# A change to a kernel

A Trainium2 kernel in Tile for eight cores. Each change is traced through the code before it is run; then its result is given, and at the end why.

## The inputs

From the reference program:

~~~python
D_MODEL = 1024
BATCH = 1
SEQ = 512
DEPTH = 2
ATT_HEADS = 8
ATT_HEAD_DIM = 64
ATT_ROPE_DIM = ATT_HEAD_DIM // 4
ATT_ROPE_THETA = 500000.0
DILATED_GROUPS = ((128, 1), (512, 4), (2048, 16))
RET_HEADS = 8
RET_QK_DIM = 64
RET_V_DIM = 2 * RET_QK_DIM
RET_THETA = 10000.0
RET_CHUNK = 128
D_FF = 4 * D_MODEL
PLE_DIM = 256
NORM_EPS = 1e-6
GN_EPS = 1e-5
MASK_VALUE = -1e30
ATT_W = ATT_HEADS * ATT_HEAD_DIM
RET_QK_W = RET_HEADS * RET_QK_DIM
RET_V_W = RET_HEADS * RET_V_DIM
IN_SPLITS = (ATT_W, ATT_W, ATT_W, RET_QK_W, RET_QK_W, RET_V_W, RET_V_W, D_MODEL, D_MODEL)
IN_WIDTH = sum(IN_SPLITS)
kernel_name = "hybrid_dilated_attn_retention_block"
_drawn_inputs = setup_float32
def setup_float32(seed: int = 0) -> dict:
    key = jax.random.key(0)
    ks = jax.random.split(key, 16)
    def dense(k, shape, fan_in):
        return jax.random.normal(k, shape, jnp.float32) * (fan_in ** -0.5)
    def gain(k):
        return 1.0 + 0.05 * jax.random.normal(k, (DEPTH, D_MODEL), jnp.float32)
    expo = 5.0 + jnp.arange(RET_HEADS, dtype=jnp.float32)
    base_logit = jnp.log(jnp.exp2(expo) - 1.0)
    ret_decay_logit = base_logit[None, None, :] + 0.1 * jax.random.normal(ks[10], (DEPTH, 2, RET_HEADS), jnp.float32)
    return {
        "x": jax.random.normal(ks[0], (BATCH, SEQ, D_MODEL), jnp.float32),
        "p": jax.random.normal(ks[1], (DEPTH, BATCH, SEQ, PLE_DIM), jnp.float32),
        "w_in": dense(ks[2], (DEPTH, D_MODEL, IN_WIDTH), D_MODEL),
        "w_att_out": dense(ks[3], (DEPTH, ATT_W, D_MODEL), ATT_W),
        "w_ret_out": dense(ks[4], (DEPTH, RET_V_W, D_MODEL), RET_V_W),
        "w_out": dense(ks[5], (DEPTH, D_MODEL, D_MODEL), D_MODEL),
        "w_mlp_up": dense(ks[6], (DEPTH, D_MODEL, D_FF), D_MODEL),
        "w_mlp_down": dense(ks[7], (DEPTH, D_FF, D_MODEL), D_FF),
        "w_ple_gate": dense(ks[8], (DEPTH, D_MODEL, D_MODEL), D_MODEL),
        "w_ple_proj": dense(ks[9], (DEPTH, PLE_DIM, D_MODEL), PLE_DIM),
        "ret_decay_logit": ret_decay_logit,
        "norm_mix_pre": gain(ks[11]),
        "norm_mix_post": gain(ks[12]),
        "norm_mlp_pre": gain(ks[13]),
        "norm_mlp_post": gain(ks[14]),
        "norm_ple": gain(ks[15]),
    }
def setup_float32(seed=0):
    import zlib
    import numpy as np
    out = dict(_drawn_inputs(seed))
    spreads = {}
    factors = {}
    for name, (base, spread) in spreads.items():
        noise = np.random.default_rng([zlib.crc32(name.encode()), seed]).standard_normal(out[name].shape)
        drawn = base * np.exp(spread * noise) if base else spread * noise
        out[name] = __import__('jax').numpy.asarray(drawn.astype(out[name].dtype))
    for name, factor in factors.items():
        out[name] = (out[name] * factor).astype(out[name].dtype)
    return out
def setup_inputs():
    return {k: jnp.asarray(v).astype(jnp.bfloat16) for k, v in setup_float32(0).items()}
~~~

## The kernel

This version passes the check below. Parts that the changes do not touch are left out, as marked.

~~~python
import numpy as np
import ml_dtypes
from concourse import mybir
import concourse.bass as bass
AF = mybir.ActivationFunctionType
ALU = mybir.AluOpType
BF = mybir.dt.bfloat16
F32 = mybir.dt.float32
AX = ("core_a", "core_b", "hbm")
NEPS, GEPS = 1e-6, 1e-5
L, S, D = 2, 512, 1024
def input_shard_spec():
# ... lines 13 to 19 left out
def _tables():
    pos = np.arange(S).reshape(8, 2, 32).transpose(1, 0, 2).reshape(-1).astype(np.float64)
    cosA = np.ones((128, S))
    sinA = np.zeros((128, S))
    perm = np.zeros((128, 128))
    for rows, rot, theta in (((0, 64), 16, 500000.0), ((64, 128), 64, 10000.0)):
        half = rot // 2
        inv = np.float32(theta) ** (-np.arange(half, dtype=np.float32) * np.float32(2.0) / np.float32(rot))
        for i in range(half):
            ang = (pos.astype(np.float32) * inv[i]).astype(np.float64)
            a, b = rows[0] + i, rows[0] + i + half
            cosA[a], cosA[b] = np.cos(ang), np.cos(ang)
            sinA[a], sinA[b] = -np.sin(ang), np.sin(ang)
            perm[a, b] = perm[b, a] = 1.0
    for q in range(128):
        if perm[q].sum() == 0:
            perm[q, q] = 1.0
    sc_q = np.ones((128, 1))
    sc_q[:64] = 0.125
    sc_k = np.ones((128, 1))
    sc_k[64:] = 0.125
    tau = np.arange(128) + 32 * (np.arange(128) // 32)
    g, c, r = np.meshgrid(np.arange(3) - 1, np.arange(12) - 4, np.arange(32), indexing="ij")
# ... lines 43 to 56 stand in the diff
    V, A, T, PO = nc.vector, nc.scalar, nc.tensor, nc.gpsimd
    out = outs[0]
    tb_, tf_ = _tables()
    dbf = nc.inline_tensor(tb_, name="ctab_bf")
    dff = nc.inline_tensor(tf_, name="ctab_f")
    pid = nc.sync.partition_id()
    from contextlib import ExitStack
    with ExitStack() as es:
        cp = es.enter_context(tc.sbuf_pool(name="consts", bufs=1))
        wp = es.enter_context(tc.sbuf_pool(name="w", bufs=1))
        ap = es.enter_context(tc.sbuf_pool(name="act", bufs=1))
        sp = es.enter_context(tc.sbuf_pool(name="small", bufs=2))
        pf = es.enter_context(tc.psum_pool(name="pf", bufs=5))
        pt = es.enter_context(tc.psum_pool(name="pt", bufs=2))
        pk = es.enter_context(tc.psum_pool(name="pk", bufs=1))
        ET = mybir.EngineType
        es.enter_context(tc.manual_schedule(engines={ET.PE, ET.Activation, ET.DVE, ET.SP, ET.Pool}))
        def load(o, i, eng=None):
            (eng or nc.sync).dma_start(out=o, in_=i)
        GR = range(2)
# ... lines 77 to 98 stand in the diff
        wz = cp.tile([128, 384], BF, name="wz")
        V.memset(wz[:], 0.0)
        m2 = cp.tile([128, 128], F32, name="m2")
        m4 = cp.tile([128, 128], F32, name="m4")
        mt = cp.tile([128, 128], F32, name="mt")
        def add_diag(o, a, b):
            V.tensor_scalar(out=mt[:], in0=itab[:], scalar1=o, scalar2=1.0 / D, op0=ALU.is_equal, op1=ALU.mult)
            V.tensor_tensor(out=a[:], in0=b[:], in1=mt[:], op=ALU.add)
        V.tensor_scalar(out=m2[:], in0=itab[:], scalar1=128.0, scalar2=1.0 / D, op0=ALU.is_equal, op1=ALU.mult)
        add_diag(64.0, m2, m2)
        add_diag(192.0, m2, m2)
        gate_t = cp.tile([1, 32], BF, name="gate_t")
        misc = pk.tile([128, 512], F32, name="misc")
        cnt = {"gate": 0, "stat": 0}
        def gate(t):
            i = cnt["gate"]
            cnt["gate"] += 1
            load(gate_t[0:1, i:i + 1], t)
        def warm(n):
            for _ in range(n):
                T.matmul(misc[:, 128:512], lhsT=wz[:, 0:128], rhs=wz[:], start=True, stop=True)
# ... lines 120 to 127 stand in the diff
               (3584, 128, 256), (4608, 256, 384))
        def win_tile():
            return wp.tile([128, 8, 832], BF, name="win", tag="win")
        def load_win(w, l, lo, hi):
            src = ins["w_in"][l]
            for base, wd, dst in WIN[lo:hi]:
                load(w[:, :, dst:dst + wd], src[:, bass.ds(pid * wd + base, wd)].rearrange("(k p) n -> p k n", p=128))
        def load_big(l, key, nm, kt, n, ch, order=None, new=True):
# ... lines 136 to 138 left out
            src = ins[nm][l].rearrange("(k p) n -> p k n", p=128)
            for k in (order or range(0, kt, ch)):
                load(w[:, k:k + ch, :], src[:, k:k + ch, :])
        gh = wp.tile([128, 512], BF, name="gh", tag="gh")
        for hf in range(2):
# ... lines 144 to 149 stand in the diff
            return full()[:, 0:256]
        def means(s, n=1, m=None):
# ... lines 152 to 166 stand in the diff
            PO.tensor_tensor(out=r[:, 0:n], in0=x, in1=nhalf[:, 0:n], op=ALU.pow)
            return r
        def plus_eps(ps, n=1):
            x = small("rx", 2)
            V.tensor_scalar(out=x[:, 0:n], in0=ps, scalar1=NEPS, scalar2=None, op0=ALU.add)
            return x[:, 0:n]
        KO = (0, 2, 4, 6, 1, 3, 5, 7)
        JS = (slice(0, 128), slice(128, 256))
        def transpose_u(u, uT, j, eng):
            tp = pt.tile([128, 4, 32], BF, name="tp", tag="tp")
            T.transpose(tp[:].rearrange("p q r -> p (q r)"), u[:, JS[j]], ident)
            if eng is A:
                A.copy(out=uT[:, j], in_=tp[:])
            else:
                V.tensor_copy(out=uT[:, j], in_=tp[:])
        def utiles():
            return sp.tile([128, 256], BF, name="u", tag="u", bufs=4), sp.tile([128, 2, 4, 32], BF, name="uT", tag="uT", bufs=4)
        def views(uT):
            return [uT[:, j, q] for j in range(2) for q in range(4)]
        def gather2(srcs, dsts):
            with tc.collective(replica_groups=G, shared_outs=[d[:] for d in dsts], sems=len(dsts)) as cc:
                incs = []
                for s, t, d in zip(cc.sems, srcs, dsts):
                    incs.append(cc.remote_dma_broadcast_einops(d[:], t, remote_sem=s, repeat="R p f -> S p R f"))
                for s, d, i in zip(cc.sems, dsts, incs):
                    cc.wait_inc(s, i, acquire=[d[:]])
        class Exchange:
            def __init__(self, dsts):
                self.cm = tc.collective(replica_groups=G, shared_outs=[d[:] for d in dsts], sems=len(dsts))
                self.cc = self.cm.__enter__()
                self.i = 0
            def send(self, dst, src, **pattern):
                s = self.cc.sems[self.i]
                self.i += 1
                inc = self.cc.remote_dma_broadcast_einops(dst, src, remote_sem=s, **pattern)
                self.cc.wait_inc(s, inc, acquire=[dst])
            def close(self):
                self.cm.__exit__(None, None, None)
# ... lines 205 to 210 left out
        def row_mm(ps, lts, w, kks, order):
            for kk in kks:
                for q in range(4):
                    T.matmul(ps[32 * q:32 * q + 32, 0:256], lhsT=lts[kk], rhs=w[:, order[kk], 256 * q:256 * q + 256],
                             start=kk == 0, stop=kk == 7, tile_position=(0, 32 * q))
        def scaled_u(h, r, gain):
            u, uT = utiles()
            for j in range(2):
                V.scalar_tensor_tensor(out=u[:, JS[j]], in0=h[:, JS[j]], scalar=r, in1=gain[:, JS[j]], op0=ALU.mult, op1=ALU.mult)
            return u, uT
        warm(9)
        ssx = small("ss")
        xj = sp.tile([128, 512], BF, name="xj", tag="pe")
        A.activation(out=xj[:], in_=xh[:], func=AF.Square, accum_out=ssx[:])
        lg = cp.tile([128, 4], F32, name="lg")
        t0 = cp.tile([128, 4], F32, name="lg0")
        t1 = cp.tile([128, 4], F32, name="lg1")
        V.tensor_copy(out=lg[:], in_=dl[:])
# ... lines 229 to 234 stand in the diff
        xu = sp.tile([128, 512], BF, name="xu", tag="pe")
        xT = [ap.tile([128, 2, 64], BF, name=f"xT{i}", tag=("qT", "kT", "va", "vr")[i]) for i in range(4)]
        for a, b in ((0, 128), (128, 256), (256, 512)):
            V.scalar_tensor_tensor(out=xu[:, a:b], in0=xh[:, a:b], scalar=rx[:, 0:1], in1=gh[:, a:b], op0=ALU.mult, op1=ALU.mult)
        for i in range(4):
            tp = pt.tile([128, 2, 64], BF, name="tp", tag="tp")
            T.transpose(tp[:].rearrange("p h r -> p (h r)"), xu[:, i * 128:i * 128 + 128], ident)
            if i % 2:
# ... lines 243 to 263 stand in the diff
        def decay(l):
            e = cp.tile([128, 800], F32, name=f"E{l}", tag="E")
            V.tensor_scalar(out=e[:], in0=dtab[:], scalar1=nlg[:, 2 * l + 1:2 * l + 2], scalar2=None, op0=ALU.mult)
            V.scalar_tensor_tensor(out=e[:], in0=dtab[:], scalar=lg[:, 2 * l:2 * l + 1], in1=e[:], op0=ALU.mult, op1=ALU.min)
            A.activation(out=e[:], in_=e[:], func=AF.Exp)
            return e
        def dist(tab, b):
            o = 288 - 256 * (b % 2) - 32 * (b // 2)
            return tab[:, o:o + 512].rearrange("p (c g r) -> p g c r", g=2, r=32)
# ... lines 273 to 281 stand in the diff
            return {
                "win": win, "ps": {}, "ko": ko,
                "x": [sp.tile([128, 512], BF, name="rp_x", tag="rp_x") for _ in range(2)],
                "qk": [ap.tile([128, 512], BF, name=nm, tag=nm) for nm in ("qT", "kT")],
# ... lines 286 to 290 left out
        def gs(g):
            return slice(256 * g, 256 * g + 256)
        def proj(P, nm, g, k0, k1):
            if k0 == 0:
                P["ps"][nm, g] = half()
            ps = P["ps"][nm, g]
            for kk in range(k0, k1):
                T.matmul(ps[:], lhsT=P["win"][:, P["ko"][kk], COL[nm]:COL[nm] + 128], rhs=ua[g][kk], start=kk == 0, stop=kk == 7)
# ... lines 299 to 311 left out
        def vproj(P, g, hb, k0=0, k1=8):
# ... lines 313 to 323 left out
        def g_act(P, g):
            P["ps"]["t", g] = tg = sp.tile([128, 256], F32, name="tgr", tag="tgr", bufs=3)
            A.activation(out=tg[:], in_=P["ps"]["G", g][:], func=AF.Tanh, scale=0.5)
        def g_dve(P, g):
            V.scalar_tensor_tensor(out=P["sg"][:, gs(g)], in0=P["ps"]["t", g][:], scalar=1.0, in1=P["ps"]["G", g][:], op0=ALU.add, op1=ALU.mult)
        def gab_act(P, i, g):
            A.activation(out=P["sng"][:, :, i, 32 * g:32 * g + 32], in_=P["ps"]["ab"[i], g][:].rearrange("p (s r) -> p s r", s=8), func=AF.Tanh, scale=0.5)
        P = phase(win, K0)
# ... lines 332 to 338 left out
        early = set()
# ... lines 340 to 344 left out
        for l in range(L):
            last = l + 1 == L
# ... lines 347 to 379 left out
            rcg = ap.tile([128, 8, 2, 64], BF, name="rcg", tag="rcg")
            X = Exchange([rca, rcr, rcg])
            AT = [None] * 4
            dg, pes = [None] * 4, [None] * 4
# ... lines 384 to 392 stand in the diff
                nmax = small("nmax")
                lo, g = 128 - 128 * (b % 2), 1 - b // 2
                V.tensor_tensor_reduce(out=sm[:].rearrange("p (g n) -> p g n", g=2), in0=qps[b][:].rearrange("p (g n) -> p g n", g=2),
                                       in1=lnm[:, g:g + 2, lo:lo + 256], scale=-1.0, scalar=3.0e38,
                                       op0=ALU.add, op1=ALU.min, accum_out=nmax[:])
                sms[b] = (sm, nmax)
            def expo(b):
                sm, nmax = sms[b]
                pe = sp.tile([128, 512], BF, name="pe", tag="pe")
                rs = small("rs")
                A.activation(out=pe[:], in_=sm[:], func=AF.Exp, scale=-1.0, bias=nmax[:], accum_out=rs[:])
                pes[b] = (pe, rs)
            def decay_mul(b):
                at = ap.tile([128, 512], BF, name="AT", tag="AT", bufs=4)
# ... lines 407 to 416 stand in the diff
                tp = pt.tile([128, 4, 128], F32, name="tp", tag="tp")
                for kb in range(4):
                    T.matmul(tp[:, kb], lhsT=pes[b][0][:, kb * 128:kb * 128 + 128], rhs=dg[b][:], start=True, stop=True)
                tps[b] = tp
            def probs_c(b):
                PT = sp.tile([128, 4, 128], BF, name="PT", tag="PT")
                A.copy(out=PT[:], in_=tps[b][:])
                PTs[b] = PT
            def pv_mm(b):
                if b == 0:
                    st["ops"] = full()
                ops = st["ops"]
                for kb in range(4):
                    T.matmul(ops[:, b * 128:b * 128 + 128], lhsT=va[:, kb].rearrange("p a b -> p (a b)"), rhs=PTs[b][:, kb], start=kb == 0, stop=kb == 3)
            def fill(nm, g, k0, k1):
# ... lines 432 to 476 stand in the diff
            for p in range(2):
                yv = half()[:].rearrange("p (b e) -> p b e", b=2)
                yvs.append(yv)
# ... lines 480 to 494 stand in the diff
                for b in range(2):
                    V.bn_stats(out=bst[:, b], in_=yvs[p][:, b])
                for b in range(2):
                    V.bn_aggr(out=mv[:, b], in_=bst[:, b])
                gx = sp.tile([128, 2], F32, name="gx", tag="gx")
                V.tensor_scalar(out=gx[:], in0=mv[:, :, 1], scalar1=GEPS, scalar2=None, op0=ALU.add)
                gr = sp.tile([128, 2], BF, name="gr", tag="gr")
                PO.tensor_tensor(out=gr[:], in0=gx[:], in1=nhalf[:, 0:2], op=ALU.pow)
                V.tensor_scalar(out=nb[:, 2 * p:2 * p + 2], in0=mv[:, :, 0], scalar1=-1.0, scalar2=None, op0=ALU.mult)
                grs.append(gr)
            for b in range(4):
# ... lines 506 to 525 stand in the diff
            X.close()
            uas = [ua_tiles(g) for g in GR]
            X = Exchange(uas[0] + uas[1])
# ... lines 529 to 533 left out
            load(pb[:], ins["p"][l, 0])
# ... lines 535 to 537 left out
            if not l:
                h = []
                for g in GR:
# ... lines 541 to 568 left out
            for i in range(2):
# ... lines 570 to 573 left out
                V.scalar_tensor_tensor(out=mA[:], in0=gt[:, 0:4], scalar=1.0, in1=pavs[i], op0=ALU.add, op1=ALU.mult)
                V.scalar_tensor_tensor(out=mB[:], in0=gt[:, 4:8], scalar=1.0, in1=pbvs[i], op0=ALU.add, op1=ALU.mult)
                V.tensor_tensor(out=mT[:], in0=mA[:], in1=mB[:], op=ALU.add)
                mTs.append(mT)
            mk = [[mTs[i][:, kk, 32 * g:32 * g + 32] for i in range(2) for kk in range(4)] for g in GR]
            ys = [full(), full()]
            MO = (0, 2, 4, 6, 1, 3, 5, 7)
            row_mm(ys[0], mk[0], W["wout"], range(0, 4), MO)
            row_mm(ys[1], mk[1], W["wout"], range(0, 4), MO)
            row_mm(ys[0], mk[0], W["wout"], range(4, 8), MO)
            row_mm(ys[1], mk[1], W["wout"], range(4, 8), MO)
            ss, t2_, t1_, r = [], [], [], []
            for g in GR:
                ss.append(sq_sum(ys[g][:, 0:256]))
                t = sp.tile([128, 256], F32, name="t2", tag="t2")
# ... lines 589 to 595 stand in the diff
                t1_.append(t)
# ... lines 597 to 602 stand in the diff
                transpose_u(u, uT, 0, A)
                transpose_u(u, uT, 1, A)
                ua2.append(gather_u(X, uT, uas[g]))
            X.close()
# ... lines 607 to 611 left out
            for g in GR:
                t = ap.tile([128, 256], F32, name=f"h{g}", tag=f"h{g}", bufs=2)
                V.scalar_tensor_tensor(out=t[:], in0=t1_[g][:], scalar=r[g][:, 0:1], in1=h[g][:], op0=ALU.mult, op1=ALU.add)
                hn.append(t)
                sq_sum(t[:], q4s[:, g:g + 1])
            h = hn
            tp = pt.tile([128, 2, 64], BF, name="tp", tag="tp")
            for j in range(2):
                T.transpose(tp[:, j], pb[:, j * 128:j * 128 + 128], ident[0:64, 0:64])
            pT = sp.tile([128, 2, 64], BF, name="pT", tag="pT")
            V.tensor_copy(out=pT[:], in_=tp[:])
            plp = full()
            for g in GR:
                for k in range(2):
# ... lines 626 to 634 stand in the diff
            pss = {}
            def up(g, j, ft):
                if j == 0:
                    pss[g, ft] = half()
                for kk in range(4 * j, 4 * j + 4):
                    T.matmul(pss[g, ft][:], lhsT=W["wup"][:, KO[kk], ft * 128:ft * 128 + 128],
                             rhs=ua2[g][kk].rearrange("p s (b a) -> p b s a", b=2), start=kk == 0, stop=kk == 7)
            def relu2(g, ft):
                rl = sp.tile([128, 256], BF, name="rl", tag="rl", bufs=3)
                A.activation(out=rl[:], in_=pss[g, ft][:], func=AF.Relu)
                V.tensor_tensor(out=hid[g][:, ft], in0=rl[:], in1=rl[:], op=ALU.mult)
            def down(ps, g, hf, rb, fts, c=None):
                lo = 512 * hf + (256 * c if c else 0)
                n = 512 if c is None else 256
                for ft in fts:
                    T.matmul(ps[:, 0:n], lhsT=hid[g][:, ft, rb * 128:rb * 128 + 128], rhs=W["wdn"][:, ft, lo:lo + n], start=ft == 0, stop=ft == 3)
            def evac(eng, g, hf, rb, ps, c=None):
                o = part[g][hf][:, rb] if c is None else part[g][hf][:, rb, gs(c)]
                i = ps[:] if c is None else ps[:, 0:256]
                if eng is A:
                    A.copy(out=o, in_=i)
                else:
                    V.tensor_copy(out=o, in_=i)
            def rs_send(g, sel_):
# ... lines 659 to 670 stand in the diff
                uas = [ua_tiles(g) for g in GR]
            X = Exchange(rsd[0] + rsd[1] + uas[0] + uas[1])
            for ft in range(4):
# ... lines 674 to 677 left out
            x24 = sp.tile([128, 2], F32, name="x24", tag="x24")
            V.tensor_scalar(out=x2[:], in0=q4, scalar1=NEPS, scalar2=None, op0=ALU.add)
            V.tensor_scalar(out=x24[:], in0=x2[:, 2:4], scalar1=4.0, scalar2=None, op0=ALU.mult)
            rp = powr(x24[:], 2)
            V.scalar_tensor_tensor(out=e2[:], in0=x2[:, 0:2], scalar=NEPS, in1=x2[:, 0:2], op0=ALU.mult, op1=ALU.mult)
            x24 = sp.tile([128, 2], F32, name="x24", tag="x24")
            V.tensor_scalar(out=x24[:], in0=x2[:, 0:2], scalar1=4.0, scalar2=None, op0=ALU.mult)
            h16 = []
# ... lines 686 to 689 left out
            pl, hpl = [], []
# ... lines 691 to 701 left out
            def down_all(g, mid=(), engs=(A, V, A, V, A), pre_=None):
                mid = list(mid) + [None] * 3
                d = [full(), full()]
                for n in range(2):
                    down(d[n], g, 0, n, range(3))
                if pre_:
                    pre_()
                for n in range(2):
                    down(d[n], g, 0, n, (3,))
                    evac(engs[n], g, 0, n, d[n])
                if mid[0]:
                    mid[0]()
                ps = full()
                down(ps, g, 1, 0, range(4))
                evac(engs[2], g, 1, 0, ps)
                if mid[1]:
                    mid[1]()
                for c in range(2):
                    ps = half()
                    down(ps, g, 1, 1, range(4), c)
# ... lines 722 to 734 stand in the diff
                win = win_tile()
                load_win(win, l + 1, 0, 6)
# ... lines 737 to 744 stand in the diff
            def gate_h(g):
                ps = full()
                row_mm(ps, hT[g], W["wgate"], range(8), KO)
# ... lines 748 to 759 stand in the diff
                jk = sp.tile([128, 256], F32, name="jk", tag="t2")
                V.tensor_tensor_reduce(out=jk[:], in0=h[g][:], in1=tbs[g][:], scale=8.0, scalar=0.0, op0=ALU.mult, op1=ALU.add, accum_out=s3[g][:, 1:2])
                sq_sum(tbs[g][:], s3[g][:, 2:3], 2.0)
            def ple_stat(g):
                st4 = means(s3[g][:, 0:3], 3)
                s4 = sp.tile([128, 4], F32, name="s4", tag="s4")
                V.tensor_copy(out=s4[:, 0:3], in_=st4)
# ... lines 767 to 798 stand in the diff
                for q in range(4):
                    load(out[0].rearrange("(s g r) n -> r g s n", s=8, g=2)[:, g, :, 256 * q:256 * q + 256], oa[32 * q:32 * q + 32], (nc.sync, A)[q % 2] if g else nc.sync)
            rn = {}
            def next_r(g):
                if not last:
                    rn[g] = powr(plus_eps(means(ss[g])))
            uTs = {}
            def next_u(g):
                if last:
                    out_rows(g)
                    return
                u, uT = scaled_u(h[g], rn[g][:, 0:1], gains["norm_mix_pre"])
                transpose_u(u, uT, 0, A)
                transpose_u(u, uT, 1, A)
                uTs[g] = uT
                ua[g] = gather_u(X, uT, uas[g])
# ... lines 815 to 818 left out
            ys[0] = full()
            rs_sum(0, 0)
            rs_sum(0, 1)
            ple_t(0)
# ... lines 823 to 825 left out
            up(1, 1, 3)
            relu2(1, 3)
            gate_h(0)
# ... lines 829 to 838 stand in the diff
                load_big(l + 1, "watt", "w_att_out", 4, 1024, 1)
                load_big(l + 1, "wret", "w_ret_out", 8, 1024, 1, order=range(0, 4))
# ... lines 841 to 851 stand in the diff
                warm(2)
            ple_tT(1)
            if not last:
                proj(P, "A", 0, 4, 8)
# ... lines 856 to 858 left out
            if not last:
                proj(P, "B", 0, 4, 8)
            ple_fin(1)
            if not last:
                ab_evac(P, 1, 0)
# ... lines 864 to 879 stand in the diff
~~~

## The check

Each version is built for the chip and then run in the instruction-level simulator with its race detector on. The run must end, and the outputs must be finite and agree with the reference within bounds. A version can fail by a data race, a semaphore race, a deadlock, NaN or inf, wrong values, a read of memory that it has not written, or a refusal by the build. The simulator fills memory that was never written with NaN and refuses most reads of bytes that still belong to an earlier tile. Tile gives a tile its slot at its first write; tiles of one tag take their slots in the order in which the code first writes them, while other ready work may be reordered; a deadlock over slots is found when the kernel is built.

## Change 1, to the kernel above

~~~diff
--- before.py
+++ after.py
@@ -43,14 +43,13 @@
     d = (32 * g + 64 * c + r).reshape(1, -1) - tau[:, None]
     ad = np.abs(d)
     m = (ad <= 64).astype(int) + ((d % 4 == 0) & (ad <= 256)) + (d % 16 == 0)
-    lnm = np.where(m > 0, np.log(np.maximum(m, 1)), -1e30)
+    code = np.array([255, 0, 53, 84])[m]
     sel = np.zeros((128, 2, 32))
     for rb in range(2):
         for pp in range(128):
             sel[pp, rb, rb * 16 + pp % 16] = 1.0
-    bf = np.concatenate([np.eye(128), perm, sel.reshape(128, 64), cosA * sc_q, sinA * sc_q, cosA * sc_k, sinA * sc_k], 1)
-    f = lnm
-    return bf.astype(ml_dtypes.bfloat16), f.astype(np.float32)
+    bf = np.concatenate([np.eye(128), perm, sel.reshape(128, 64), np.tile(np.eye(32), (4, 4)) / D, cosA * sc_q, sinA * sc_q, cosA * sc_k, sinA * sc_k], 1)
+    return bf.astype(ml_dtypes.bfloat16), code.astype(np.uint8)
 def kernel(tc, ins, outs):
     nc = tc.nc
     G = [list(range(8))]
@@ -77,22 +76,22 @@
         xh = wp.tile([128, 512], BF, name="xh", tag="xh")
         for hf in range(2):
             load(xh[hf * 64:hf * 64 + 64, :], ins["x"][0, :, hf * 512:hf * 512 + 512], (nc.sync, A)[hf])
-        cb = cp.tile([128, 2368], BF, name="cb")
-        load(cb[:, 0:320], dbf[:, 0:320], A)
+        cb = cp.tile([128, 2496], BF, name="cb")
+        load(cb[:, 0:448], dbf[:, 0:448], A)
         pre = cp.tile([128, 2], F32, name="pre")
         V.memset(pre[:], 0.0)
         A.activation(out=pre[:], in_=pre[:], func=AF.Exp)
         lnm = cp.tile([128, 3, 384], F32, name="lnm")
         ident, perm = cb[:, 0:128], cb[:, 128:256]
         sel = cb[:, 256:320].rearrange("p (b m) -> p b m", b=2)
-        cosq, sinq, cosk, sink = (cb[:, 320 + 512 * i:832 + 512 * i] for i in range(4))
+        cosq, sinq, cosk, sink = (cb[:, 448 + 512 * i:960 + 512 * i] for i in range(4))
         nhalf = cp.tile([128, 4], F32, name="nhalf")
         V.memset(nhalf[:], -0.5)
         itab = cp.tile([128, 128], F32, name="itab")
         PO.iota(itab[:], pattern=[[1, 128]], base=128, channel_multiplier=-1, allow_small_or_imprecise_dtypes=True)
         dl = cp.tile([128, 4], BF, name="dl")
         load(dl[:], ins["ret_decay_logit"].rearrange("a b c -> (a b c)").unsqueeze(0).to_broadcast([128, 4]), PO)
-        load(cb[:, 320:2368], dbf[:, 320:2368], PO)
+        load(cb[:, 448:2496], dbf[:, 448:2496], PO)
         dtab = cp.tile([128, 800], F32, name="dtab")
         for q in range(4):
             PO.iota(dtab[32 * q:32 * q + 32], pattern=[[1, 800]], base=-288 - 64 * q, channel_multiplier=-1, allow_small_or_imprecise_dtypes=True)
@@ -120,8 +119,7 @@
         gains = {}
         def load_gain(l, nm):
             t = wp.tile([128, 256], BF, name=f"g_{nm}", tag=f"g_{nm}")
-            for q in range(4):
-                load(t[32 * q:32 * q + 32, :], ins[nm][l, 256 * q:256 * q + 256].unsqueeze(0).to_broadcast([32, 256]))
+            load(t[:], ins[nm][l].rearrange("(q n) -> q n", q=4).unsqueeze(1).to_broadcast([4, 32, 256]))
             gains[nm] = t
         W = {}
         WIN = ((0, 64, 0), (1536, 64, 64), (512, 64, 128), (2048, 64, 192), (1024, 64, 640), (2560, 128, 704),
@@ -144,6 +142,9 @@
             load(gh[hf * 64:hf * 64 + 64, :], ins["norm_mix_pre"][0, hf * 512:hf * 512 + 512].unsqueeze(0).to_broadcast([64, 512]))
         win = win_tile()
         load_win(win, 0, 0, 4)
+        code = sp.tile([128, 1152], mybir.dt.uint8, name="code", tag="sm")
+        load(code[:], dff[:, :])
+        load_win(win, 0, 4, 5)
         def full():
             return pf.tile([128, 512], F32, name="mm", tag="mm")
         def half():
@@ -152,15 +153,18 @@
             i = cnt["stat"] % 32
             cnt["stat"] += 1
             ps = misc[:, 4 * i:4 * i + n]
-            T.matmul(ps, lhsT=(m or m4)[:], rhs=s, start=True, stop=True)
+            parts = s if isinstance(s, list) else [s]
+            for k, x in enumerate(parts):
+                T.matmul(ps, lhsT=(m or m4)[:], rhs=x, start=k == 0, stop=k == len(parts) - 1)
             return ps
         def small(nm, n=1):
             return sp.tile([128, n], F32, name=nm, tag=nm, bufs=4)
         def sq_sum(src, acc=None, scale=1.0):
+            n = src.shape[-1]
             junk = sp.tile([128, 256], BF, name="junk", tag="junk", bufs=2)
             if acc is None:
                 acc = small("ss")[:]
-            A.activation(out=junk[:], in_=src, func=AF.Square, scale=scale, accum_out=acc)
+            A.activation(out=junk[:, 0:n], in_=src, func=AF.Square, scale=scale, accum_out=acc)
             return acc
         def powr(x, n=1):
             r = small("pw", 4)
@@ -229,6 +233,8 @@
         V.tensor_scalar(out=t0[:], in0=lg[:], scalar1=0.0, scalar2=None, op0=ALU.min)
         V.scalar_tensor_tensor(out=t1[:], in0=t0[:], scalar=2.0, in1=lg[:], op0=ALU.mult, op1=ALU.subtract)
         A.activation(out=t1[:], in_=t1[:], func=AF.Exp)
+        xas = [ap.tile([128, 8, 128], BF, name=f"xa{i}", tag=("part00", "part01", "part10", "part11")[i]) for i in range(4)]
+        X = Exchange(xas)
         rx = powr(plus_eps(means(ssx[:], 1, m2)))
         warm(3)
         K0 = (0, 4, 1, 5, 2, 6, 3, 7)
@@ -243,21 +249,23 @@
                 V.tensor_copy(out=xT[i][:], in_=tp[:])
             else:
                 A.copy(out=xT[i][:], in_=tp[:])
-        xas = [ap.tile([128, 8, 128], BF, name=f"xa{i}", tag=("part00", "part01", "part10", "part11")[i]) for i in range(4)]
-        gather2([t[:].rearrange("p k r -> p (k r)") for t in xT], xas)
+        for i in range(4):
+            X.send(xas[i][:], xT[i][:].rearrange("p k r -> p (k r)"), repeat="R p f -> S p R f")
+        X.close()
+        lnf = lnm[:].rearrange("p g n -> p (g n)")
+        V.tensor_scalar(out=lnf, in0=code[:], scalar1=255.0, scalar2=-1e30, op0=ALU.is_equal, op1=ALU.mult)
+        V.scalar_tensor_tensor(out=lnf, in0=code[:], scalar=float(np.log(2.0) / 53), in1=lnf, op0=ALU.mult, op1=ALU.add)
         xvs = [x[:, :, 64 * j:64 * j + 64] for x in xas for j in range(2)]
         ua = [[x[:, :, 32 * g:32 * g + 32] for x in xvs] for g in GR]
         V.tensor_scalar(out=t1[:], in0=t1[:], scalar1=1.0, scalar2=None, op0=ALU.add)
         A.activation(out=t1[:], in_=t1[:], func=AF.Ln)
         gate(xT[3][0:1, 1, 0:1])
-        load_win(win, 0, 4, 6)
-        load(lnm[:].rearrange("p g n -> p (g n)"), dff[:, :])
+        load_win(win, 0, 5, 6)
         load_win(win, 0, 6, 7)
         load_win(win, 0, 7, 8)
         xb = [sp.tile([128, 256], BF, name=f"xb{g}", tag="u", bufs=4) for g in GR]
         for g in GR:
-            for q in range(4):
-                load(xb[g][32 * q:32 * q + 32, :], ins["x"][0, 32 * g:32 * g + 32, 256 * q:256 * q + 256])
+            load(xb[g][:], ins["x"][0, 32 * g:32 * g + 32].rearrange("r (q n) -> q r n", q=4))
         V.tensor_tensor(out=lg[:], in0=t0[:], in1=t1[:], op=ALU.subtract)
         nlg = cp.tile([128, 4], F32, name="nlg")
         V.tensor_scalar(out=nlg[:], in0=lg[:], scalar1=-1.0, scalar2=None, op0=ALU.mult)
@@ -273,9 +281,7 @@
         def gcr(t):
             return t.rearrange("p (g c r) -> p g c r", g=2, r=32)
         E = [decay(0)]
-        add_diag(32.0, m4, m2)
-        for o in (96.0, 160.0, 224.0):
-            add_diag(o, m4, m4)
+        V.tensor_copy(out=m4[:], in_=cb[:, 320:448])
         warm(5)
         COL = {"A": 0, "B": 128, "G": 256, "a": 384, "b": 512}
         def phase(win, ko=KO):
@@ -384,9 +390,13 @@
             st = {}
             qps, rps, sms = {}, {}, {}
             def qk_mm(b):
-                qps[b] = full()
+                if b < 2:
+                    qps[b] = full()
+                    rps[b] = full()
+                else:
+                    rps[b] = full()
+                    qps[b] = full()
                 T.matmul(qps[b][:], lhsT=qT[0:64, b * 128:b * 128 + 128], rhs=kT[0:64, :], start=True, stop=True)
-                rps[b] = full()
                 T.matmul(rps[b][:], lhsT=kT[64:128, b * 128:b * 128 + 128], rhs=qT[64:128, :], start=True, stop=True)
             def mask_max(b):
                 sm = sp.tile([128, 512], F32, name="sm", tag="sm")
@@ -407,10 +417,8 @@
                 V.tensor_tensor(out=gcr(at[:]), in0=gcr(rps[b][:]), in1=dist(E[l], b), op=ALU.mult)
                 AT[b] = at
             def norm_diag(b):
-                ri = small("ri")
-                V.reciprocal(out=ri[:], in_=pes[b][1][:])
                 d = sp.tile([128, 128], BF, name="dg", tag="dg")
-                V.tensor_scalar(out=d[:], in0=ident, scalar1=ri[:, 0:1], scalar2=None, op0=ALU.mult)
+                PO.tensor_scalar(out=d[:], in0=ident, scalar1=pes[b][1][:, 0:1], scalar2=None, op0=ALU.divide)
                 dg[b] = d
             tps, PTs = {}, {}
             def probs_t(b):
@@ -432,45 +440,44 @@
                 if (nm, g) not in early:
                     proj(P, nm, g, k0, k1)
             qk_mm(0)
-            if not l:
-                proj(P, "G", 0, 0, 8)
-            proj(P, "G", 1, 0, 4)
+            fill("G", 0, 0, 8)
+            fill("G", 1, 0, 4)
             mask_max(0)
             expo(0)
             decay_mul(0)
+            norm_diag(0)
             qk_mm(1)
-            proj(P, "G", 1, 4, 8)
+            fill("G", 1, 4, 8)
             if not l:
                 g_act(P, 0)
+            decay_mul(1)
+            mask_max(1)
+            expo(1)
+            g_act(P, 1)
+            norm_diag(1)
+            if not l:
                 g_dve(P, 0)
-            mask_max(1)
-            norm_diag(0)
-            expo(1)
-            decay_mul(1)
-            g_act(P, 1)
             g_dve(P, 1)
             qk_mm(2)
+            decay_mul(2)
             probs_t(0)
             probs_c(0)
             if ("a", 0) not in early:
                 proj(P, "a", 0, 0, 8)
                 gab_act(P, 0, 0)
+            proj(P, "a", 1, 0, 4)
+            qk_mm(3)
+            decay_mul(3)
             mask_max(2)
-            norm_diag(1)
+            proj(P, "a", 1, 4, 8)
             expo(2)
-            decay_mul(2)
-            qk_mm(3)
-            proj(P, "a", 1, 0, 4)
-            mask_max(3)
+            gab_act(P, 0, 1)
             norm_diag(2)
             probs_t(1)
-            pv_mm(0)
             probs_c(1)
+            mask_max(3)
             expo(3)
-            decay_mul(3)
             norm_diag(3)
-            proj(P, "a", 1, 4, 8)
-            gab_act(P, 0, 1)
             yvs, grs, dgrs = [], [], []
             nb = sp.tile([128, 4], F32, name="nb", tag="nb")
             z = sp.tile([128, 4, 128], BF, name="z", tag="z", bufs=1)
@@ -480,15 +487,17 @@
                 for b in range(2):
                     for jb in range(4):
                         T.matmul(yv[:, b], lhsT=AT[jb][:, (2 * p + b) * 128:(2 * p + b) * 128 + 128], rhs=vr[:, jb], start=jb == 0, stop=jb == 3)
+            pv_mm(0)
             probs_t(2)
             probs_c(2)
             pv_mm(1)
+            if ("b", 0) not in early:
+                proj(P, "b", 0, 0, 8)
             probs_t(3)
             probs_c(3)
             pv_mm(2)
-            proj(P, "b", 0, 0, 4)
+            proj(P, "b", 1, 0, 4)
             pv_mm(3)
-            proj(P, "b", 0, 4, 8)
             for p in range(2):
                 bst = sp.tile([128, 2, 6], F32, name="st", tag="st")
                 mv = sp.tile([128, 2, 2], F32, name="mv", tag="mv")
@@ -506,20 +515,20 @@
                 A.activation(out=z[:, b], in_=yvs[b // 2][:, b % 2], func=AF.Identity, bias=nb[:, b:b + 1])
             for g in GR:
                 A.activation(out=sna[:, :, 32 * g:32 * g + 32], in_=st["ops"][:, gs(g)].rearrange("p (c r) -> p c r", r=32), func=AF.Copy, scale=0.5)
-            gab_act(P, 1, 0)
+            if ("b", 0) not in early:
+                gab_act(P, 1, 0)
             for p in range(2):
                 dgr = sp.tile([128, 2, 128], BF, name="dgr", tag="dgr")
                 V.tensor_tensor(out=dgr[:], in0=ident.unsqueeze(1).to_broadcast([128, 2, 128]), in1=grs[p][:].unsqueeze(2).to_broadcast([128, 2, 128]), op=ALU.mult)
                 dgrs.append(dgr)
-            proj(P, "b", 1, 0, 5)
+            proj(P, "b", 1, 4, 8)
+            gab_act(P, 1, 1)
             zt = pt.tile([128, 4, 128], F32, name="tp", tag="tp")
             for b in range(4):
                 T.matmul(zt[:, b], lhsT=z[:, b], rhs=dgrs[b // 2][:, b % 2], start=True, stop=True)
             for g in GR:
                 V.scalar_tensor_tensor(out=snr[:, :, 32 * g:32 * g + 32], in0=zt[:, 2 * g:2 * g + 2].rearrange("p b (c r) -> p (b c) r", r=32), scalar=0.25,
                                        in1=sg[:, gs(g)].rearrange("p (c r) -> p c r", r=32), op0=ALU.mult, op1=ALU.mult)
-            proj(P, "b", 1, 5, 8)
-            gab_act(P, 1, 1)
             X.send(rca[:], sna[:], rearrange="R p S f -> S p R f")
             X.send(rcr[:], snr[:], rearrange="R p S f -> S p R f")
             X.send(rcg[:].rearrange("p s a r -> p s (a r)"), sng[:].rearrange("p s a r -> p s (a r)"), rearrange="R p S f -> S p R f")
@@ -589,7 +598,7 @@
                 V.tensor_tensor(out=t[:], in0=ys[g][:, 0:256], in1=g12[:], op=ALU.mult)
                 t2_.append(t)
             for g in GR:
-                warm(1)
+                warm(2)
                 r.append(powr(plus_eps(means(ss[g]))))
                 t = sp.tile([128, 256], F32, name="t1", tag="t1")
                 V.tensor_tensor(out=t[:], in0=ys[g][:, 0:256], in1=g1[:], op=ALU.mult)
@@ -597,6 +606,8 @@
             warm(3)
             ua2 = []
             for g in GR:
+                if g:
+                    warm(2)
                 u, uT = utiles()
                 for j in range(2):
                     V.scalar_tensor_tensor(out=u[:, JS[j]], in0=t2_[g][:, JS[j]], scalar=r[g][:, 0:1], in1=hg[g][:, JS[j]], op0=ALU.mult, op1=ALU.add)
@@ -626,9 +637,17 @@
                     for q in range(4):
                         T.matmul(plp[32 * q:32 * q + 32, gs(g)], lhsT=pT[:, k, 32 * g:32 * g + 32], rhs=W["wproj"][:, k, 256 * q:256 * q + 256],
                                  start=k == 0, stop=k == 1, tile_position=(0, 32 * q))
+            for g in GR:
                 sq_sum(plp[:, gs(g)], q4s[:, 2 + g:3 + g])
+            warm(6)
             if not last:
                 E.append(decay(l + 1))
+            hT = []
+            def hT_make(g):
+                t = sp.tile([128, 2, 4, 32], BF, name=f"hT{g}", tag=f"hT{g}", bufs=1)
+                transpose_u(h16[g], t, 0, A)
+                transpose_u(h16[g], t, 1, A)
+                hT.append(views(t))
             hid = [ap.tile([128, 4, 256], BF, name=f"hid{g}", tag=f"hid{g}") for g in GR]
             part = [[ap.tile([128, 2, 512], BF, name=f"part{g}{hf}", tag=f"part{g}{hf}") for hf in range(2)] for g in GR]
             rsd = [[ap.tile([128, n, 512], BF, name=f"rsd{g}{i}", tag=f"rsd{g}{i}") for i, n in enumerate((2, 1, 1))] for g in GR]
@@ -659,12 +678,13 @@
                 srcs = (part[g][0][:], part[g][1][:, 0:1], part[g][1][:, 1:2])
                 for i in sel_:
                     X.send(rsd[g][i][:], srcs[i], rearrange="R (S a) b n -> S (R a) b n")
-            def rs_sum(g, hf):
+            def rs_sum(g, hf, dst=None):
+                dst = dst or ys[g]
                 for rb in range(2):
                     src = rsd[g][0][:, rb] if hf == 0 else rsd[g][1 + rb][:, 0]
                     for c in range(2):
                         q = 2 * hf + c
-                        T.matmul(ys[g][32 * q:32 * q + 32, 0:256], lhsT=sel[:, rb], rhs=src[:, gs(c)], start=rb == 0, stop=rb == 1, tile_position=(0, 32 * q))
+                        T.matmul(dst[32 * q:32 * q + 32, 0:256], lhsT=sel[:, rb], rhs=src[:, gs(c)], start=rb == 0, stop=rb == 1, tile_position=(0, 32 * q))
             if last:
                 uas = [[wp.tile([128, n, 256], BF, name=f"oa{g}", tag=t)[:, 0:8]] for g, (n, t) in enumerate(((16, "watt"), (32, "wret")))]
             else:
@@ -722,13 +742,7 @@
                     evac(engs[3 + c], g, 1, 1, ps, c)
                     if c == 0 and mid[2]:
                         mid[2]()
-            hT = []
-            def hT_make(g):
-                t = sp.tile([128, 2, 4, 32], BF, name=f"hT{g}", tag=f"hT{g}", bufs=1)
-                transpose_u(h16[g], t, 0, A)
-                transpose_u(h16[g], t, 1, A)
-                hT.append(views(t))
-            down_all(0)
+            down_all(0, (lambda: hT_make(0), lambda: hT_make(1)))
             rs_send(0, (0, 1, 2))
             gate(part[0][1][0:1, 1, 0:1])
             if not last:
@@ -737,8 +751,6 @@
                 load_gain(l + 1, "norm_mix_pre")
             for ft in range(4):
                 up(1, 0, ft)
-            hT_make(0)
-            hT_make(1)
             gm = gains["norm_mlp_post"]
             ys = [None, None]
             g1s, tbs, tTs, s3, s_, rr, gps, hps, hb = ({} for _ in range(9))
@@ -748,12 +760,12 @@
                 t = sp.tile([128, 256], F32, name="g1s", tag="t1")
                 A.copy(out=t[:], in_=ps[:, 0:256])
                 g1s[g] = t
-            def ple_t(g):
+            def ple_t(g, yq=None):
                 s3[g] = sp.tile([128, 4], F32, name="s3", tag="s3")
                 tbs[g], tTs[g] = utiles()
                 for j in range(2):
                     V.tensor_tensor(out=tbs[g][:, JS[j]], in0=ys[g][:, JS[j]], in1=gm[:, JS[j]], op=ALU.mult)
-                sq_sum(ys[g][:, 0:256], s3[g][:, 0:1])
+                sq_sum((yq or ys[g])[:, 0:256], s3[g][:, 0:1])
             def ple_tT(g):
                 transpose_u(tbs[g], tTs[g], 0, A)
                 transpose_u(tbs[g], tTs[g], 1, V)
@@ -767,32 +779,36 @@
                 xs_ = small("xs_")
                 V.tensor_scalar(out=xs_[:], in0=s4[:, 0:1], scalar1=e2[:, g:g + 1], scalar2=None, op0=ALU.add)
                 s_[g] = powr(xs_[:])
-                xa = small("xa")
+                xr, xa = small("xr"), small("xa")
                 sc = s_[g][:, 0:1]
-                hps[g] = sp.tile([128, 256], F32, name="hp", tag="hp")
-                V.scalar_tensor_tensor(out=xa[:], in0=s4[:, 2:3], scalar=sc, in1=s4[:, 1:2], op0=ALU.mult, op1=ALU.add)
-                V.scalar_tensor_tensor(out=xa[:], in0=xa[:], scalar=sc, in1=x24[:, g:g + 1], op0=ALU.mult, op1=ALU.add)
+                V.reciprocal(out=xr[:], in_=xs_[:])
+                V.scalar_tensor_tensor(out=xr[:], in0=s4[:, 2:3], scalar=xr[:, 0:1], in1=x24[:, g:g + 1], op0=ALU.mult, op1=ALU.add)
+                V.scalar_tensor_tensor(out=xa[:], in0=s4[:, 1:2], scalar=sc, in1=xr[:], op0=ALU.mult, op1=ALU.add)
                 V.tensor_scalar(out=xa[:], in0=xa[:], scalar1=4 * NEPS, scalar2=None, op0=ALU.max)
                 rr[g] = powr(xa[:])
-                V.scalar_tensor_tensor(out=hps[g][:], in0=tbs[g][:], scalar=sc, in1=hpl[g][:], op0=ALU.mult, op1=ALU.add)
             def ple_g(g, kks):
                 if kks[0] == 0:
                     gps[g] = half()
                 row_mm(gps[g], views(tTs[g]), W["wgate"], kks, KO)
             def ple_fin(g):
-                V.scalar_tensor_tensor(out=g1s[g][:], in0=gps[g][:], scalar=s_[g][:, 0:1], in1=g1s[g][:], op0=ALU.mult, op1=ALU.add)
                 tg = sp.tile([128, 256], F32, name="tg", tag="tgr", bufs=3)
-                A.activation(out=tg[:], in_=g1s[g][:], func=AF.Tanh, scale=rr[g][:, 0:1])
-                V.tensor_tensor(out=tg[:], in0=tg[:], in1=pl[g][:], op=ALU.mult)
+                hps[g] = sp.tile([128, 256], F32, name="hp", tag="hp")
                 if last:
                     t = ap.tile([128, 256], BF, name=f"hb{g}")
-                    V.tensor_tensor(out=t[:], in0=tg[:], in1=hps[g][:], op=ALU.add)
                     hb[g] = t
                 else:
                     t = ap.tile([128, 256], F32, name=f"h{g}", tag=f"h{g}", bufs=2)
-                    V.tensor_tensor(out=t[:], in0=tg[:], in1=hps[g][:], op=ALU.add)
-                    h[g] = t
-                    ss[g] = sq_sum(t[:])
+                    ss[g] = []
+                for c in JS:
+                    V.scalar_tensor_tensor(out=g1s[g][:, c], in0=gps[g][:, c], scalar=s_[g][:, 0:1], in1=g1s[g][:, c], op0=ALU.mult, op1=ALU.add)
+                    A.activation(out=tg[:, c], in_=g1s[g][:, c], func=AF.Tanh, scale=rr[g][:, 0:1])
+                V.scalar_tensor_tensor(out=hps[g][:], in0=tbs[g][:], scalar=s_[g][:, 0:1], in1=hpl[g][:], op0=ALU.mult, op1=ALU.add)
+                for c in JS:
+                    V.tensor_tensor(out=tg[:, c], in0=tg[:, c], in1=pl[g][:, c], op=ALU.mult)
+                    V.tensor_tensor(out=t[:, c], in0=tg[:, c], in1=hps[g][:, c], op=ALU.add)
+                    if not last:
+                        ss[g].append(sq_sum(t[:, c]))
+                h[g] = t
             def out_rows(g):
                 oa = uas[g][0]
                 X.send(oa, hb[g][:], repeat="R p f -> S p R f")
@@ -829,10 +845,13 @@
             ple_stat(0)
             ple_g(0, range(8))
             if last:
-                down_all(1, (lambda: (rs_send(1, (0,)), next_u(0)),), pre_=lambda: ple_fin(0))
+                down_all(1, (lambda: rs_send(1, (0,)),), pre_=lambda: ple_fin(0))
+                rs_send(1, (1, 2))
+                next_u(0)
             else:
-                down_all(1, (lambda: (rs_send(1, (0,)), next_r(0)), lambda: next_u(0)), pre_=lambda: ple_fin(0))
-            rs_send(1, (1, 2))
+                down_all(1, (lambda: rs_send(1, (0,)), lambda: next_r(0), None), pre_=lambda: ple_fin(0))
+                rs_send(1, (1, 2))
+                next_u(0)
             if not last:
                 gate(part[1][1][0:1, 1, 0:1])
                 load_win(win, l + 1, 6, 8)
@@ -841,11 +860,14 @@
                 P = phase(win)
             gate_h(1)
             ys[1] = full()
-            rs_sum(1, 0)
+            yq = full()
+            for t in (ys[1], yq):
+                rs_sum(1, 0, t)
             if not last:
                 proj(P, "A", 0, 0, 4)
-            rs_sum(1, 1)
-            ple_t(1)
+            for t in (ys[1], yq):
+                rs_sum(1, 1, t)
+            ple_t(1, yq)
             if not last:
                 proj(P, "B", 0, 0, 4)
             else:
@@ -864,16 +886,24 @@
                 vproj(P, 0, 0)
                 vproj(P, 0, 1)
                 vevac(P, 0)
+                proj(P, "a", 0, 0, 8)
                 next_r(1)
+                gab_act(P, 0, 0)
                 rope_mm(P, 0, 0)
                 rope_mm(P, 1, 0)
+                proj(P, "b", 0, 0, 6)
                 next_u(1)
                 ua_gate = uTs[1][0:1, 1, 3, 0:1]
+                proj(P, "b", 0, 6, 8)
+                gab_act(P, 1, 0)
                 proj(P, "G", 0, 0, 8)
                 g_act(P, 0)
                 for i in range(2):
                     rope_dve(P, i, 0)
                 g_dve(P, 0)
+                early = {("a", 0), ("b", 0), ("G", 0)}
+                warm(4)
             else:
+                warm(12)
                 next_u(1)
             X.close()
~~~

### Trace

1. Hunks in order.
 - Tables: `lnm` becomes uint8 `code`, and `dbf` gains 128 columns.
 - `cb` is 2496 wide, with cos/sin starting at 448.
 - `load_gain` and `xb`: four loads become one.
 - `code` tile under tag "sm"; `load_win` split again.
 - `means` takes a list; `sq_sum` sizes `junk`.
 - The `xas` exchange uses `Exchange`; `lnm` is rebuilt on VectorE.
 - `m4` is copied from `cb`.
 - Attention order changes: the `full()` calls in `qk_mm`, `norm_diag` on GpSimd, `fill`, `pv_mm`, the "b" projections.
 - Extra `warm` calls; `sq_sum(plp)` split out; `hT_make` moved.
 - `rs_sum` gets `dst`, `ple_t` gets `yq`.
 - `ple_stat` algebra; `ple_fin` in halves; tail order; `early`.

2. Tables. Columns: 128+128+64+128+4·512 = 2496, matching `cb`. The first load covers 0:448, the second 448:2496, and the views start at 448+512i, ending at 2496. `np.tile(np.eye(32),(4,4))/D` gives 1/1024 wherever p≡q mod 32. The old `m4` put 1/D at differences 0, ±64 (from `m2`) and −96, −32, 32, 96, so it is the same matrix, and 1/1024 is exact in bf16. `m2` still comes from `itab`. The only printed `means` before the `m4` copy passes `m2` explicitly.

3. Mask. `[255,0,53,84][m]` with m in 0..3. Times ln2/53: 53 gives ln2, and 84 gives 1.09857 against ln3 = 1.09861. Code 255 gives −1e30 from the `is_equal` times −1e30, plus a negligible 3.3. Width is 3·12·32 = 1152 for `code`, `lnf` and `dff`. `lnf` is fully written by the first instruction before the in-place second. The tile takes 1152 bytes of a 2048-byte "sm" slot, and its last reader precedes every printed `mask_max`.

4. Merged loads. `t[:]` is [128,256], and the source is [4,32,256] with a stride-zero middle dim. Element order is q, then row, then n, so partition 32q+r gets slice q, as the four loads did. Does the differing rank get refused? The counts match (32768), only the DRAM side has the extra dim, and the SBUF side keeps partitions in dim 0, which is what the Trainium skill asks. The skill does not say whether a DMA's two shapes must agree in rank; this stays a residual risk.
 `load_win` ranges are (0,4),(4,5),(5,6),(6,7),(7,8): all eight entries.

5. First exchange. `Exchange(xas)` opens four semaphores; sends i=0..3 use sems 0..3 once each. Every core sends i before waiting on i, so no wait cycle arises. `xT[i]` is written by the transpose copies before its send. Tags "part00".. hold 8·128·2 = 2048 bytes, equal to a `part` tile. `X.close()` precedes the reads through `ua`.

6. `means` with a list: matmul 0 has start, matmul 1 stop, same column of `misc`. Could a `warm` start clear the bits between? The PSUM page of the Trainium skill says a start clears the whole bank. The loop issues the two back to back on TensorE under `manual_schedule`, so no start intervenes. The sum over both halves equals the old 256-wide sum. Tag "ss" has 4 buffers; the tail's four accumulators fit, since the two mid-layer ones were consumed earlier.

7. PSUM slots in attention, five in "mm". For l=0: q0, r0, G0, G1, q1 fill five. r1 waits for q0, freed by `mask_max(0)`, which precedes it. Then r2, q2 find r0, r1, q1 or G slots released by earlier lines. At `qk_mm(3)`: q2, a1, r3, q3 are live, as a0 was read by `gab_act` and r2 by `decay_mul(2)`. Later yv0, yv1, ops, b0, b1 make exactly five. b1 is begun before `gab_act(P,1,0)`, yet needs only the fifth slot, since q3 was read by `mask_max(3)` and a1 by `gab_act(P,0,1)`. No cycle.

8. SBUF slots there. "dg" has 2: `norm_diag(2)` reuses dg0 after `probs_t(0)`; `norm_diag(3)` reuses dg1 after `probs_t(1)`. "pe" has 2: `expo(2)` follows `probs_t(0)`, `expo(3)` follows `probs_t(1)`. "PT" has 2: `probs_c(2)` follows `pv_mm(0)`, `probs_c(3)` follows `pv_mm(1)`. "sm": `mask_max(3)` follows `expo(1)`.

9. `norm_diag` on GpSimd: `ident` and the row sum `rs` are SBUF, output SBUF, no PSUM operand. The row sum is positive because the max contributes exp(0)=1. `op0=ALU.divide` replaces reciprocal and multiply with the same value. The Trainium skill gives no list of GpSimd ALU operations that excludes it.

10. `early`. The layer-0 tail sets {a0, b0, G0}, after `proj`, `gab_act` and `g_dve` for each. Layer 1 skips exactly these: `fill("G",0..)`, the guarded a and b blocks, `g_act(P,0)` and `g_dve(P,0)` under `if not l`. `gab_act(P,1,0)` is guarded as well. Layer 0 has them all run in place. The weight columns come from `load_win(win, l+1, 6, 8)` earlier in the tail, and `ua[0]` from `next_u(0)`. In the tail a, two rope tiles, b and G are five at most if each rope holds one; `rope_mm` itself is left out.

11. `hT_make` runs in `down_all(0)`'s middle slots. `h16 = []` and its loop stand before `down_all`'s call, and `hT` is appended 0 then 1 before `gate_h(0)`. `row_mm` positions are unaffected.

12. `rs_sum`/`yq`. ys1, yq, A0, B0 plus the gate tile are five. Each quadrant's group has start at rb 0 and stop at rb 1. Other quadrants are independent, as the PSUM page states, so c=1's start does not disturb c=0. VectorE reads `ys[1]`, ScalarE reads `yq`: separate banks with the same sums.
 `sq_sum(plp)` after both groups: g=1's start clears bits, not the finished data.

13. `ple_stat`: the old form ((s2·sc+s1)·sc+x24) equals s2/xs + x24 + s1·sc with sc = xs^−½. `xr` is written by `reciprocal` before use. In `ple_fin`, `hps` is written before its halves are read; `tbs` stays live to there, ahead of `next_u`'s "u" tile for that g. `h[g]=t` in the last layer puts `hb` in `h`, with `out_rows` reading `hb`.

14. Exchange order in the tail: six reduce sends, then the gathers; each takes the next semaphore with its own dst, the same on every core. Moving `next_u(0)` after `rs_send(1,(1,2))` only permutes this. The sources `part[1]` are evacuated in `down_all(1)`.

15. Weighing: no race, slot cycle or unwritten read was found. The riskiest new access is the two-matmul accumulation in `misc`, closed by the back-to-back loop in `means`. Next come the rank-changing DMA and GpSimd divide, which nothing printed contradicts. The forecast is a pass.

Verdict before the run: it passes the check (chance of passing: 80 in 100).

### Result

The version was refused by the build.

~~~text
AssertionError: tensor_scalar on nc.gpsimd: op0=divide and op1=bypass must each be one of bypass, add, subtract, mult, max, min, is_equal, is_gt, is_ge, is_le, is_lt, the Pool engine's TENSOR_SCALAR op set (neuron-cc: NCC_IXCG966 "Instruction engine check failed (Pool)"; a bit-vector op pair is a Vector-engine-only form there, NCC_IBIR766). not_equal and the bit-vector ops run on nc.vector.tensor_scalar; divide, pow, mod and abs_max on neither engine's tensor_scalar
~~~

## Trying a fix

The build refuses a `tensor_scalar` on `nc.gpsimd` whose `op0=divide` and `op1=bypass` are not both in the Pool set; it adds that divide is in neither engine's `tensor_scalar`. The only printed line of that form is in `norm_diag`: `PO.tensor_scalar(out=d[:], in0=ident, scalar1=pes[b][1][:, 0:1], scalar2=None, op0=ALU.divide)`. `scalar2=None` gives the bypass. The change put it in place of a VectorE `reciprocal` and a multiply. A repair can form 1/sum elsewhere and leave GpSimd an operation that it has. Moving the divide to VectorE would not do. `V.reciprocal` in place on the row sum, whose only printed reader is `norm_diag`, followed by a GpSimd `mult`, keeps the diagonal on GpSimd. No other printed `tensor_scalar` divides, and `pow` appears only in `tensor_tensor`.

~~~diff
--- before.py
+++ after.py
@@ -419,5 +419,6 @@
             def norm_diag(b):
                 d = sp.tile([128, 128], BF, name="dg", tag="dg")
-                PO.tensor_scalar(out=d[:], in0=ident, scalar1=pes[b][1][:, 0:1], scalar2=None, op0=ALU.divide)
+                V.reciprocal(out=pes[b][1][:], in_=pes[b][1][:])
+                PO.tensor_scalar(out=d[:], in0=ident, scalar1=pes[b][1][:, 0:1], scalar2=None, op0=ALU.mult)
                 dg[b] = d
             tps, PTs = {}, {}
~~~

Both `mult` and bypass are in the printed set. The reciprocal follows `expo(b)` in every order, Tile makes the GpSimd multiply wait for it, and no tile or slot is added. VectorE now waits for the row sum before later work, but `expo(b)` needs only earlier VectorE work, so no cycle appears. The refusal stopped the build early, so a fault in the unrun rest, such as PSUM slots in the reordered tail, may still show. Chance of passing: 74 in 100.

The patched version passed the check.

The run confirms that this divide was the only thing the check refused, and the rest of change 1 passed once the divide was replaced; the patched version was not run on a chip. The patch cures the fault for the check. It gives up one part of the change: VectorE again issues a reciprocal for each block, while the diagonal multiply stays on GpSimd. A separate `ri` tile, as in the removed lines, could hold the reciprocal as well.

## Why change 1 failed

The deciding rule is that an operation has to belong to the set of the very instruction and engine that issue it. The rule comes from the message; the operand spaces and the sign of the row sum have no bearing on it. Before the change, `V.reciprocal` formed the inverse and a VectorE `tensor_scalar` with `op0=ALU.mult` applied it, so no `tensor_scalar` had to divide.

On a chip. The build refuses this version, so no program exists and nothing reaches a chip.

The trace in hindsight. Step 9 went wrong. It checked memory spaces and the sign of the row sum, then let the operation through with "The Trainium skill gives no list of GpSimd ALU operations that excludes it." Not having met a list that excludes the operation was taken as permission. The printed code gave cause for doubt: the removed lines reached the same quotient through `V.reciprocal` and `ALU.mult`, and no other printed `tensor_scalar` uses `divide`. The printed `PO.tensor_tensor(... op=ALU.pow)` shows only that pow is accepted in another instruction. The exact set is taken from the message.

Step 15 named the `misc` accumulation as riskiest and put the divide behind it, beside the merged loads. The patched version passed with both the accumulation and the merged loads in place.

To carry over. When a change moves a `tensor_scalar` to GpSimd or gives it a new `op0` or `op1`, check that operation against that engine's set for that very instruction; `divide` belongs to neither engine's `tensor_scalar`, and `pow` accepted in a `tensor_tensor` proves nothing about it.
